# A change to a kernel

A Trainium2 kernel in raw Bass. Each change is traced through the code before it is run; then its result is given, and at the end why.

## The inputs

From the reference program:

~~~python
D_MODEL = 1024
BATCH = 1
SEQ = 256
DEPTH = 1
ATTN_HEADS = 8
ATTN_KV_HEADS = 2
ATTN_GROUP = ATTN_HEADS // ATTN_KV_HEADS
ATTN_HEAD_DIM = 64
ATTN_WIDTH = ATTN_HEADS * ATTN_HEAD_DIM
KV_WIDTH = ATTN_KV_HEADS * ATTN_HEAD_DIM
WINDOW = 128
ATTN_BLOCK = 128
HGRN_HEADS = 4
HGRN_DK = 128
HGRN_DV = 128
HGRN_WIDTH = HGRN_HEADS * HGRN_DK
HGRN_V_WIDTH = HGRN_HEADS * HGRN_DV
HGRN_CHUNK = 32
N_BRANCHES = 2
IN_WIDTH = ATTN_WIDTH + 2 * KV_WIDTH + 2 * HGRN_WIDTH + 2 * HGRN_V_WIDTH + N_BRANCHES * D_MODEL
PEER_HEADS = 8
PEER_N_KEYS = 128
PEER_N_EXPERTS = PEER_N_KEYS * PEER_N_KEYS
PEER_KEY_DIM = 128
PEER_TOPK = 16
PEER_TOKEN_BLOCK = 128
EPS = 1e-6
MASK_VALUE = -1e30
N_MEM = 256
D_MIX = D_MODEL
D_A = D_MIX // 4
D_B = D_MIX // 4
D_C = D_MIX // 2
H_A = 4
H_B = 4
H_C = 4
DH_A = D_A // H_A
DH_B = D_B // H_B
DH_C = D_C // H_C
CHUNK = 128
CONV_B = 31
CONV_C = 4
CONV_F = 3
N_XHEADS = 4
DH_X = D_MODEL // N_XHEADS
D_FF = ((8 * D_MODEL // 3 + 255) // 256) * 256
def setup_inputs(seed=0):
    out = dict(first_inputs(seed))
    for name, value in second_inputs(seed + 1).items():
        if name != "x":
            out[name + "_2"] = value
    return out
def setup_inputs(seed=0):
    import zlib
    import numpy as np
    out = dict(_drawn_inputs(seed))
    spreads = {}
    factors = {'hgrn_lb_logits': 3.351,
     'norm_mix_g_2': 2.989,
     'b_igate_2': 64.0,
     'ln_a_g_2': 8.0,
     'ln_a_b_2': 8.0,
     'conv_b_b_2': 4.061,
     'gn_b_g_2': 8.0,
     'gn_b_b_2': 8.0,
     'conv_c_b_2': 3.574,
     'hn_c_g_2': 7.824,
     'skip_c_2': 8.0,
     'norm_x_g_2': 8.0,
     'norm_mem_g_2': 8.0,
     'norm_ffn_g_2': 11.962,
     'conv_f_b_2': 17.227,
     'final_g_2': 7.844}
    for name, (base, spread) in spreads.items():
        noise = np.random.default_rng([zlib.crc32(name.encode()), seed]).standard_normal(out[name].shape)
        drawn = base * np.exp(spread * noise) if base else spread * noise
        out[name] = __import__('jax').numpy.asarray(drawn.astype(out[name].dtype))
    for name, factor in factors.items():
        out[name] = (out[name] * factor).astype(out[name].dtype)
    return out
~~~

## The kernel

This version passes the check below. Parts that the changes do not touch are left out, as marked.

~~~python
from contextlib import ExitStack
import numpy as np
import concourse.bass as bass
from concourse import mybir
ALU = mybir.AluOpType
ACT = mybir.ActivationFunctionType
F32 = mybir.dt.float32
F32R = mybir.dt.float32r
BF16 = mybir.dt.bfloat16
F16 = mybir.dt.float16
U32 = mybir.dt.uint32
I32 = mybir.dt.int32
AX = mybir.AxisListType.X
P = 128
D = 1024
T = 256
TB = 2
KD = D // P
DFF = 2816
EPS = 1e-6
LN_EPS = 1e-5
NEG = -1e30
UNIT = 1024
NRAW = 4
NSPL = 3
OB = 8
OP = OB // 2
GATE_UP = 2.0 ** 15
NG = 32
NJ = P // NG
NPK = P // NJ
TD = T - NG
NGRP = TD // OB
EARLY = 10
# ... lines 35 to 41 stand in the diff
MEM_AT = 81
GATHERS = {}
for _g, _u in enumerate(DOT_AT + [P + _n for _n in ACC_AT]):
    GATHERS.setdefault(max(_u - 5, REP_AT), []).append(_g)
STREAMS = [
    ("w_in_t", 18),
    ("w_in_hi", 4),
    ("w_in_g", 16),
    ("w_ap", 4),
    ("w_hp", 4),
    ("w_out", 8),
    ("w_pq", 16),
    ("u", 128),
    ("v", 128),
    ("w_xk", 6),
    ("w2_t", 8),
    ("w2_o", 4),
    ("w2_v", 2),
    ("w2_u", 2),
    ("w_xv", 8),
    ("w2_out", 8),
    ("w_xk2", 2),
# ... lines 64 to 91 left out
BASE, NU = {}, 0
for _name, _k in STREAMS:
    BASE[_name] = NU
    NU += _k
def pair_table():
# ... lines 97 to 104 left out
    for name, a, b, size, by in stages:
        first[name] = len(last)
        for u in range(a, b, size):
            n[by] += 1
            last.append(BASE[name] + u + size - 1)
            freed.append((by, n[by]))
# ... lines 111 to 120 left out
def low_table():
    out, n = [], {"lo_dve": 0, "lo_pool": 0}
    for i in range(NU):
        by = "lo_pool" if on_pool(i) else "lo_dve"
        n[by] += 1
        out.append((by, n[by]))
# ... lines 127 to 138 left out
NBEST = sum(BEST_OF)
# ... lines 140 to 147 left out
hd_pe hd_act hd_dve hd_pool mask xv_ev cr_pe cr_act cr_dve
ff_a ff_c ff_g ff_h ff_lo
own_act own_dve own_pool zeros x_sq hi_half lo_half lo_first f_xd f_act hd_mask
pk_idx pk_rep pk_used pk_act v_tile v_b v_sum v_tr u_low u_join u_sum u_even ident_r x_g
# ... lines 152 to 160 left out
        self.lists, self.marks = [[], [], [], []], set()
    def step(self, n=1):
        for _ in range(n):
# ... lines 164 to 177 left out
def build(nc, x, mem, wdram, keep_d, con0_d, con1_d, con2_d, keys_d, w2c_d, gf_d, gf2_d,
          gffn_d, utab, out):
    ctx = ExitStack()
    with ctx:
# ... lines 182 to 185 left out
        banks = [ctx.enter_context(nc.psum_tensor(f"bank{i}", [P, 512], F32)) for i in range(8)]
# ... lines 187 to 314 left out
        best = a2(30976, 128)
        posu = a2(31104, 384)
        posf = a2(31488, 256)
        bex = scw[:, 256:384]
        sel_i = [scw[:, 0:128], scw[:, 128:256]]
        acts = t3(A2[:, 0:P * TD], P)
        hrep = a2(31744, 1024)
        pk_acc = hrep
        pk_idx = small[:, 16:16 + NPK].bitcast(U32)
        pk_gate, pk_dot, pk_co, pk_f = (small[:, o:o + NPK] for o in (48, 80, 112, 144))
        def pk_slot(g):
            return g % 3 if g < EARLY else 3 + g % 3
        def pk_buf(g):
            return a2((26112, 27136, 16896, 28672, 29696, 30720)[pk_slot(g)], 1024)
        def pk_landed(g):
            return s_pick[pk_slot(g)], 16 * ((g if g < EARLY else g - EARLY) // 3 + 1)
        def both_cuts(n):
            z, o = (first_cut, n * T) if n < 2 else (hT, n % 8 * T)
            return t3(z[:, :], 2)[:, :, o:o + TD]
        def cut(part, n):
            return both_cuts(n)[:, part, :]
        u_part = first_cut[:, 3 * T:3 * T + TD]
# ... lines 337 to 345 stand in the diff
            return (s["ev_act"], PAIR_FREED[PAIR["u"] + n // 2][1]) if n % 2 else (s["u_even"], n // 2 + 1)
        v_banks = (0, 1, 2, 3, 5, 6, 4, 4)
        out_banks = ((7, 0), (1, 2))
        def v_cols(k):
            return 256 if k == KD - 1 else 0
        memx = a3(0, 2048)
        mscr = a3(2048, 2048)
        yT = two(sub(R3, 0, 2048), 8)
        mT = two(sub(R3, 2048, 4096), 8)
        assert 8192 + at0 + 2048 <= TD * 70 and 8192 + at0 + 4096 <= TD * 79
        C2 = pick(A3, 0, OFF2)
        gfin = A3[:, NCON2:NCON2 + D]
        wc = A3[:, NCON2 + D:NCON2 + D + 1536].rearrange("p (q h e) -> p q h e", q=3, h=4)
        kT2 = t3(memx, 8)
        v2 = mscr
        scr3 = a3(4096, 2048)
        vT = t3(a3(6144, 2048), 8)
        vb = t3(a3(8192, 1536), 6)
        x_sq = a3(10240, 4096)
        xg_sum, xg_mean, xg_rstd = small[:, 8:12], small[:, 12:14], small[:, 14:16]
        hm = a3(4096, 1024)
        hm2 = a3(5120, 1024)
# ... lines 368 to 400 left out
        p2 = t4(a3(8192, 2048), 4, 2)
# ... lines 402 to 414 left out
        def pe_program(e):
            free = [None] * 8
            side, mid = Side(), Side()
            pair = [0]
            def use(b):
                if free[b]:
                    e.wait_ge(*free[b])
                free[b] = None
# ... lines 423 to 428 left out
            def tr(o, i):
                k = i.shape[0]
                return e.transpose(o, i, ident[0:k, 0:k])
# ... lines 432 to 439 left out
            def norm_pe(j, src, bks=(0, 1, 2, 3), spins=(0, 0)):
                for b in range(TB):
                    if spins[b]:
                        spin(spins[b], 7)
                    for k2 in range(4):
# ... lines 445 to 447 left out
                        for kk in range(2):
                            ins = tr(banks[bks[k2]][:, (kk * 2 + b) * P:(kk * 2 + b + 1) * P],
# ... lines 450 to 453 left out
            def norm_tile(j, src, b, k):
# ... lines 455 to 460 left out
                ins = tr(banks[k % 4][:, o:o + P], src[:, b * D + k * P:b * D + (k + 1) * P])
                if b:
                    ins.then_inc(s["n_tr"], 1)
            def first_head(src, spins):
                def tile(b, k):
# ... lines 466 to 471 left out
                    ins = tr(banks[k % 4][:, o:o + P], src[:, b * D + k * P:b * D + (k + 1) * P])
# ... lines 473 to 507 left out
            def norm_head(j, src, u0, spins):
                for b in range(TB):
# ... lines 510 to 535 left out
            def lin_T(u0, units, src, K, first=None, after=None, steps=(1,), c0=0):
                per = KD // K
                for u in range(units):
                    i = u0 + u
                    wv = [z.rearrange("p (n k c) -> p n k c", n=per, k=K) for z in unit(i)]
                    for j in range(per):
                        n = u * per + j
                        q = pair[0]
                        bk = 4 + q % 3
                        if n % 2 == 0:
                            use(bk)
                        for k in range(K):
                            if n == 0 and first:
                                first(k)
                            ins = three(banks[bk][:, (n % 2) * 256:(n % 2 + 1) * 256 - c0], [z[:, j, k, :] for z in wv],
                                        [z[:, k, c0:T] for z in src], k == 0, k == K - 1)
                            if 2 * (j * K + k + 1) == KD:
                                mid.step()
                        if n % 2:
                            by, n_ev = PAIR_FREED[q]
                            free[bk] = (s[by], n_ev)
                            pair[0] += 1
                    ins.then_inc(s["w"], 1)
                    if after:
                        after(u)
                    side.step(steps[(i + 1) % len(steps)])
# ... lines 562 to 566 left out
            def wide(u0, u1, steps=(1,)):
                both = t4(hT[:, :], 2, KD)
                for u in range(u0, u1):
# ... lines 570 to 573 left out
                    for k in range(KD):
                        if k == JOIN_AT and u and u - 1 not in ADDED:
# ... lines 576 to 578 left out
                        if 2 * (k + 1) == KD:
                            mid.step()
                    ins.then_inc(s["w"], 1)
                    free[4 + u % 3] = u_freed(u)
                    pair[0] += u % 2
                    side.step(steps[(i + 1) % len(steps)])
            def lin_A(u0, src, K, N, bks, ready, pair=True, split=None):
# ... lines 586 to 596 left out
                for u in range(units - 2 if pair else units):
# ... lines 598 to 600 left out
                    mid.step()
# ... lines 602 to 637 left out
            def attention(blk):
# ... lines 639 to 653 left out
                for kv in range(2):
                    for a in range(blk + 1):
# ... lines 656 to 658 left out
                        for q in range(4):
                            ins = tr(banks[g][:, q * P:(q + 1) * P], Ev[:, 4 * kv + q, a * P:(a + 1) * P])
# ... lines 661 to 684 left out
            def hgrn_inner(z):
# ... lines 686 to 688 left out
                for q in range(2):
                    for b in range(TB):
# ... lines 691 to 701 left out
            def hgrn_mid():
                e.wait_ge(s["hg_dve"], 9)
                for b in range(TB):
                    use(b)
                    for h in range(4):
                        ins = tr(banks[b][:, h * P:(h + 1) * P], h_kd[:, h * T + b * P:h * T + (b + 1) * P])
# ... lines 708 to 721 left out
            def hgrn():
# ... lines 723 to 725 left out
                for b in range(TB):
# ... lines 727 to 729 left out
                                 q_s[:, h * T + b * P:h * T + (b + 1) * P])
                    ins.then_inc(s["hg_pe"], 1)
                    free[2 + b] = (s["hg_dve"], 11 + b)
                mid.lists[0].append(hgrn_mid())
                yield
                for n in (0, 2, 4, 6):
                    hgrn_rec(n)
                    yield
                hgrn_inner(1)
                yield
                hgrn_out(3)
                hgrn_out(4)
                yield
                hgrn_out(7)
                free[7], free[3] = (s["hg_dve"], 20), (s["hg_dve"], 21)
                yield
                yield
                yield
                for z in range(2):
                    e.wait_ge(s["hg_act"], 8 + z)
                    use(1 + z)
                    mm(banks[1 + z][:, :], C1("mean128"), h_sq[:, z * 512:(z + 1) * 512]).then_inc(s["hg_pe"], 1)
# ... lines 752 to 758 stand in the diff
                for q, z in enumerate([sel_i[0], sel_i[1], bex]):
# ... lines 760 to 766 stand in the diff
                o2 = og[:, :].rearrange("p (m j i r) -> p m j i r", m=OP, j=2, r=2)
                for g in range(NGRP):
                    G = NGRP * half + g
                    bk = gate_bank(half, g)
                    yield
                    e.wait_ge(s["g_og"], G + 1)
                    use(bk)
                    for q in range(OB):
                        for j in range(2):
                            ins = mm(banks[bk][:, q * 64:(q + 1) * 64], o1[:, q // 2, :, q % 2], o2[:, q // 2, j, :, q % 2],
                                     j == 0, j == 1)
                    ins.then_inc(s["g_pe"], 1)
                    free[bk] = (s["g_mul"], G + 1)
                    yield
            def mem_norm():
                for _ in range(4 + 2 + 2):
                    yield
                for k2 in range(4):
                    use(7)
                    for b in range(TB):
                        e.wait_ge(s["n_scaled"], SCALED[2] + 4 * b + k2 + 1)
                        for kk in range(2):
                            ins = tr(banks[7][:, (kk * 2 + b) * P:(kk * 2 + b + 1) * P],
# ... lines 790 to 799 left out
            def gate_rows():
# ... lines 801 to 812 left out
                for c in range(2):
                    tr(banks[1][:, c * 4:c * 4 + 4], Rr[:, c * P:(c + 1) * P])
                    tr(banks[1][:, 8 + c * 4:12 + c * 4], emm[:, c * P:(c + 1) * P])
                tr(banks[1][:, 16:20], t0[:, P:T]).then_inc(s["gr_pe"], 1)
                free[1] = (s["gr_dve"], 5)
                yield
            def mixer_a():
# ... lines 820 to 824 left out
                for h in range(4):
                    for b in range(TB):
# ... lines 827 to 864 left out
            def mixer_c():
# ... lines 866 to 878 left out
                for b in range(TB):
# ... lines 880 to 889 left out
                mid.lists[0].append(mask_mid())
# ... lines 891 to 894 left out
                    for h in (2 * j, 2 * j + 1):
                        for c in range(2):
                            o = (h % 2) * 256 + c * P
                            ins = mm(banks[j][:, o:o + P], kTm[:, h, c * P:(c + 1) * P], qTm[:, h, c * P:(c + 1) * P])
                    ins.then_inc(s["hd_pe"], 1)
                    free[j] = (s["hd_dve"], j + 1)
                head_mask(0).then_inc(s["hd_pe"], 1)
                yield
                e.wait_ge(s["hd_pool"], 1)
                for j in range(2):
                    e.wait_ge(s["hd_act"], 6 + 2 * j)
                    use(2 + j)
                    for h in (2 * j, 2 * j + 1):
                        ins = mm(banks[2 + j][:, (h % 2) * 129:(h % 2) * 129 + 129], ksc[:, h, :], vn1[:, 0, h, :])
                    ins.then_inc(s["hd_pe"], 1)
                    free[2 + j] = (s["hd_act"], 9 + j)
                yield
                for h in range(4):
                    e.wait_ge(s["hd_dve"], h // 2 + 1)
                    e.wait_ge(s["hd_act"], 9 + h // 2)
                    use(h)
                    for c in range(2):
# ... lines 917 to 923 stand in the diff
                    e.wait_ge(s["hd_dve"], 10 + 2 * j)
                    use(2 + j)
                    for h in (2 * j, 2 * j + 1):
                        for c in range(2):
                            o = (h % 2) * 256 + c * P
# ... lines 929 to 935 stand in the diff
            def cross_scores(h2, b):
                e.wait_ge(s["ev_act"], PAIR_FREED[PAIR["w_xq"] + 2 * h2 + 1][1])
                use(b)
                pb = t3(banks[b][:, :], 2)
                for q in range(2):
                    for k in range(2):
                        ins = mm(pb[:, q, :], qT2[:, 2 * (2 * h2 + q) + k, b * P:(b + 1) * P],
                                 kT2[:, 2 * (2 * h2 + q) + k, :], k == 0, k == 1)
                ins.then_inc(s["cr_pe"], 1)
                free[b] = (s["cr_act"], 6 * h2 + b + 1)
# ... lines 946 to 951 stand in the diff
                        yield
                    mid.lists[0].append(cross_mid(h2))
# ... lines 954 to 969 stand in the diff
                        use(i)
                        for j in range(2):
                            for a in range(2):
                                ins = mm(banks[i][:, j * 256:(j + 1) * 256],
                                         v2[:, a * D + (2 * h + j) * P:a * D + (2 * h + j + 1) * P],
                                         pT2[:, a, h, :], a == 0, a == 1)
                        ins.then_inc(s["cr_pe"], 1)
                        free[i] = (s["cr_dve"], 6 * h2 + 5 + i)
                        side.marks.add(f"o{h}")
                    yield
            e.wait_ge(s["zeros"], 1)
            first_head(scr, (15, 0, 1))
            lin_T(BASE["w_in_t"] + 2, 2, hTs, KD)
            e.wait_ge(s_con1, 16)
            i = BASE["w_in_t"] + 4
            use(6)
            wv = [t3(z, KD) for z in unit(i)]
            for k in range(KD):
                ins = three(banks[6][:, 0:256], [z[:, k, :] for z in wv], [z[:, k, :] for z in hTs], k == 0, k == KD - 1)
            ins.then_inc(s["w"], 1)
            wv = [t3(z, KD) for z in unit(i + 1)]
            for b in range(TB):
# ... lines 992 to 999 left out
            side.lists[1].append(hgrn())
# ... lines 1001 to 1014 left out
            for b in range(TB):
# ... lines 1016 to 1026 left out
            wide(62, G_DENSE)
            side.lists[0] += [gates(0), gates(1)]
            wide(G_DENSE, NWIDE)
# ... lines 1030 to 1040 left out
            def turn(k):
                e.wait_ge(*((s["v_sum"], k + 1) if k < 6 else (s["v_b"], 7)))
                for b in range(TB):
# ... lines 1044 to 1046 left out
                    ins = tr(banks[bk][:, k % 4 * P:(k % 4 + 1) * P], vT[:, k, b * P:(b + 1) * P])
                ins.then_inc(s["v_tr"], 1)
            for n in range(126):
# ... lines 1050 to 1059 left out
                if n == MEM_AT:
                    side.lists[0].append(mem_norm())
# ... lines 1062 to 1080 left out
            for h in range(2):
                for b in range(TB):
# ... lines 1083 to 1087 left out
            mid.lists[0].append(last_turns())
            side.lists[0].append(bridge())
# ... lines 1090 to 1093 left out
            side.lists[2].append(gate_rows())
            lin_T(BASE["w2_t"], 2, hTs, KD, normed(3))
            lin_T(BASE["w2_t"] + 2, 2, hTs, KD)
            side.lists[0].append(mixer_b())
            side.lists[1].append(mixer_c())
# ... lines 1099 to 1101 left out
            for i in range(2):
                wv = [t3(z, 4) for z in unit(BASE["w2_v"] + i)]
                for b in range(TB):
# ... lines 1105 to 1114 left out
            side.lists[2].append(mixer_a())
            lin_T(BASE["w2_u"], 2, hTs, KD)
            for i in range(2):
                bks = ((4, 5), (6, 7))[i]
                lin_A(BASE["w_xv"] + 4 * i, mT, KD, 512, bks, lambda k: None, False)
                for b in range(TB):
# ... lines 1121 to 1132 left out
            side.lists[0].append(norm_x())
            lin_T(BASE["w_xk2"], 2, mT, KD)
            side.drain()
            side.lists[0].append(cross())
            lin_T(BASE["w_xq"], 8, hTs, KD, normed(4))
            def head_ready(k):
                h = k // 2
                side.until(f"o{h}")
                e.wait_ge(s["cr_dve"], 6 * (h // 2) + 5 + h % 2)
# ... lines 1142 to 1145 left out
        def act_program(e):
# ... lines 1147 to 1149 left out
            def act(o, i, func, **kw):
                return e.activation(o, i, func, **kw)
# ... lines 1152 to 1166 left out
            def residual_squares(r, scratch, blocks=range(TB)):
# ... lines 1168 to 1197 left out
            def lin_T(u0, units, evict, after=None, per=1, steps=(1,)):
                for u in range(units):
                    i = u0 + u
                    hi(i + 2)
                    if (u + 1) * per % 2 == 0:
                        q = pair[0]
                        e.wait_ge(s["w"], i + 1)
                        evict((u + 1) * per - 2, t3(banks[4 + q % 3][:, :], 2))
                        pair[0] += 1
                    if after:
                        after(u)
                    side.step(steps[(i + 1) % len(steps)])
# ... lines 1210 to 1248 left out
            def hgrn():
# ... lines 1250 to 1265 left out
                for b in range(TB):
# ... lines 1267 to 1314 left out
            def cut_acts(n):
# ... lines 1316 to 1320 left out
                act(cut(0, n), acts[:, n, :], ACT.Copy).then_inc(s["ca_hi"], 1)
            def mem_norm():
                e.wait_ge(s_mem, 32)
                e.wait_ge(s["ca_lo"], 79)
                for b in range(TB):
# ... lines 1326 to 1403 left out
            def mixer_c():
# ... lines 1405 to 1420 left out
                for b in range(TB):
# ... lines 1422 to 1430 left out
                    e.wait_ge(*((s["hd_pe"], 3), (s["hd_mask"], 1))[h // 2])
                    for c in range(2):
                        o = (h % 2) * 256 + c * P
                        ins = act(Em[:, h, c, :], banks[2 + h // 2][:, o:o + P], ACT.Exp, scale=-1.0,
                                  bias=Rc[:, 4 * c + h:4 * c + h + 1])
                    ins.then_inc(s["hd_act"], 1)
                e.wait_ge(s["mc_act"], 11)
                for h in range(4):
                    e.wait_ge(s["hd_act"], h + 1)
                    act(ksc[:, h, :], knm[:, h, :], ACT.Copy, scale=Em[:, h, 0, P - 1:P]).then_inc(s["hd_act"], 1)
                yield
                for j in range(2):
                    e.wait_ge(s["hd_pe"], 4 + j)
                    act(cn[:, 2 * j:2 * j + 2, :], t3(banks[2 + j][:, 0:258], 2), ACT.Copy).then_inc(s["hd_act"], 1)
                yield
                for h in range(4):
                    e.wait_ge(s["hd_pe"], 6 + h)
                    act(comb[:, h, :], banks[h][:, 258:387], ACT.Copy, scale=wic[:, h:h + 1]).then_inc(s["hd_act"], 1)
                yield
                yield
                yield
                e.wait_ge(s["hd_dve"], 8)
# ... lines 1453 to 1459 stand in the diff
                    act(yT[0][:, 4 + 2 * j:6 + 2 * j, :], xcT[:, 2 * j:2 * j + 2, :], ACT.Copy).then_inc(s["hd_act"], 1)
                yield
                side.marks.update(("y_c0", "y_c1"))
                yield
            def cross():
                for h2 in range(2):
                    while pair[0] - PAIR["w_xq"] < 2 * (h2 + 1):
                        yield
                    for b in range(TB):
                        g = 2 * h2 + b
                        nm, sm_ = sx[:, 8 * g + 2:8 * g + 4], sx[:, 8 * g + 4:8 * g + 6]
                        e.wait_ge(s["cr_dve"], 6 * h2 + 2 * b + 1)
                        for q in range(2):
                            ins = act(p2[:, g, q, :], t3(banks[b][:, :], 2)[:, q, :], ACT.Exp, bias=nm[:, q:q + 1],
                                      scale=1.0 / 16.0, accum_out=sm_[:, q:q + 1])
                        ins.then_inc(s["cr_act"], 1)
                        yield
                    for b in range(TB):
                        e.wait_ge(s["cr_pe"], 6 * h2 + 3 + b)
                        act(pT2[:, :, 2 * h2:2 * h2 + 2, b * P:(b + 1) * P], t4(banks[2 + b][:, :], 2, 2), ACT.Copy
                            ).then_inc(s["cr_act"], 1)
                    yield
                    for i in range(2):
                        h = 2 * h2 + i
                        e.wait_ge(s["cr_pe"], 6 * h2 + 5 + i)
                        act(oT2[0][:, 2 * h:2 * h + 2, :], t3(banks[i][:, :], 2), ACT.Copy).then_inc(s["cr_act"], 1)
# ... lines 1486 to 1518 left out
            side.lists[1].append(hgrn())
            lin_T(BASE["w_in_t"] + 14, 4, lambda n, pb: take_in(n + 8, pb))
            lin_A(BASE["w_in_hi"], 4, 2, pair=False)
            for b in range(TB):
# ... lines 1523 to 1527 left out
            side.lists[2].append(late_gates())
            lin_T(BASE["w_in_g"], 16, take_gate)
            def after_dve(n, pb):
                pass
# ... lines 1532 to 1542 left out
            hi(BASE["w_pq"] + 1)
            norm_hi_tiles(1, "g_ffn")
            act(ident_r[:, :], ident, ACT.Copy).then_inc(s["ident_r"], 1)
            lin_T(BASE["w_pq"], 16, copy_to(qT))
            for b in range(TB):
                for g in range(4):
                    e.wait_ge(s["sc_pe"], 4 * b + g + 1)
                    act(sc_store[b][:, g * 512:(g + 1) * 512], banks[g][:, :], ACT.Copy).then_inc(s["sc_act"], 1)
            def gelu(n0):
                def f(n, pb):
                    if TD * (n0 + n + 2) > 15872:
                        e.wait_ge(s["rt_dve"], 8)
                    if TD * (n0 + n + 2) > 16896:
                        e.wait_ge(s["pk_used"], EARLY)
                    act(acts[:, n0 + n:n0 + n + 2, :], pb[:, :, 0:TD], ACT.Gelu).then_inc(s["ev_act"], 1)
                return f
            def rep_h(u):
                if REP_AT < u < REP_AT + NJ:
                    q = slice(NG * (u - REP_AT), NG * (u - REP_AT + 1))
                    e.wait_ge(s["pk_rep"], 1)
                    act(hrep[q, :], hrep[0:NG, :], ACT.Copy).then_inc(s["pk_rep"], 1)
            side.lists[0] += [routing(0), routing(1)]
            def take_low(n):
# ... lines 1566 to 1571 stand in the diff
                if n:
                    e.wait_ge(s["u_join"], joined(n))
                e.wait_ge(s["w"], BASE["u"] + n + 1)
                act(u_part, banks[4 + n % 3][:, 0:TD], ACT.Copy).then_inc(s["u_low"], 1)
            def place(n):
                if TD * (n + 1) > 15872:
                    e.wait_ge(s["rt_dve"], 8)
                if TD * (n + 1) > 16896:
                    e.wait_ge(s["pk_used"], EARLY)
                return acts[:, n, :]
            def take_high(n, func):
                pair[0] += n % 2
                if n not in ADDED:
                    e.wait_ge(s["u_join"], joined(n + 1))
                    act(place(n), banks[4 + n % 3][:, TD:2 * TD], func).then_inc(s["ev_act" if n % 2 else "u_even"], 1)
                elif func == ACT.Gelu:
                    take_sum(n)
            def take_sum(n):
                e.wait_ge(*u_summed(n))
                act(acts[:, n, :], acts[:, n, :], ACT.Gelu).then_inc(s["ev_act" if n % 2 else "u_even"], 1)
            late = None
            for u in range(P):
                if 0 < u <= NWIDE:
                    take_low(u - 1)
                if late is None:
                    hi(BASE["u"] + u + 2)
                if u == 0:
                    own(act(small[:, 251:252], mhalf, ACT.Gelu))
                if 2 <= u < NWIDE + 2:
# ... lines 1601 to 1607 stand in the diff
                    rep_h(u)
                    side.step(U1_STEPS[(BASE["u"] + u + 1) % len(U1_STEPS)])
                    if u == 61:
                        side.drain()
                    continue
                if u == 126:
                    cut_acts(0)
                    cut_acts(1)
                side.step()
            e.wait_ge(s["w"], BASE["u"] + P)
            gelu(NWIDE)(0, t3(banks[4 + pair[0] % 3][:, :], 2))
            pair[0] += 1
            e.wait_ge(s["pk_used"], NPK)
            act(pk_co, pk_dot, ACT.Gelu).then_inc(s["pk_act"], 1)
            for n in range(128):
                if n == 125:
                    cut_acts(127)
                if n < 127:
                    hi(BASE["v"] + n + 2)
                if n == 62:
                    side.drain()
                if n != 125:
# ... lines 1630 to 1633 left out
                if n == MEM_AT:
                    side.lists[0].append(mem_norm())
# ... lines 1636 to 1640 left out
            side.lists[0].append(bridge())
# ... lines 1642 to 1654 left out
            def take2(n0):
                def f(n, pb):
                    n += n0
                    dst, func = ((aT, ACT.Copy) if n < 2 else (gT, ACT.Sigmoid) if n < 4 else
                                 (xcT[:, n - 4:n - 2, :], ACT.Copy) if n < 8 else
                                 (ocT[:, n - 8:n - 6, :], ACT.Sigmoid) if n < 12 else (uT, ACT.Gelu))
                    act(dst, pb, func).then_inc(s["ev_act"], 1)
                return f
            side.lists[2].append(gate_rows())
            lin_T(BASE["w2_t"], 2, take2(0))
            lin_T(BASE["w2_t"] + 2, 2, take2(2))
            side.lists[0].append(mixer_b())
            side.lists[1].append(mixer_c())
# ... lines 1668 to 1672 left out
            act(vg, banks[4 + pair[0] % 3][:, :], ACT.Gelu).then_inc(s["ev_act"], 1)
            pair[0] += 1
            side.step()
            side.lists[2].append(mixer_a())
            lin_T(BASE["w2_u"], 2, take2(12))
            for i in range(2):
                lin_A(BASE["w_xv"] + 4 * i, 4, pair=False)
                for b in range(TB):
# ... lines 1681 to 1691 left out
            side.lists[0].append(norm_x())
            lin_T(BASE["w_xk2"], 2, copy_to(kT2, 6))
            side.drain()
            side.lists[0].append(cross())
# ... lines 1696 to 1707 left out
            def ffn_rest(u):
                if u % 2 == 0 and 2 <= u < 46:
# ... lines 1710 to 1712 left out
                    act(gF[:, z:z + T], cF[:, z:z + T], ACT.Gelu, bias=K_("cfb", j, j + 1)).then_inc(s["ff_g"], 1)
                elif u % 2 and 3 <= u < 47:
# ... lines 1715 to 1727 left out
            for b in range(TB):
# ... lines 1729 to 1734 left out
        def dve_program(e):
# ... lines 1736 to 1830 left out
            def lin_T(u0, units, evict=None, before=None, per=1, steps=(1,)):
                for u in range(units):
                    i = u0 + u
                    lo(i + 2)
                    if before:
                        before(u)
                    if (u + 1) * per % 2 == 0:
                        q = pair[0]
                        if evict:
                            e.wait_ge(s["w"], i + 1)
                            evict((u + 1) * per - 2, t3(banks[4 + q % 3][:, :], 2))
                        pair[0] += 1
                    side.step(steps[(i + 1) % len(steps)])
# ... lines 1844 to 1896 left out
            def hgrn():
# ... lines 1898 to 1937 left out
                for b in range(TB):
# ... lines 1939 to 2117 left out
            def pick_u(u):
                if u == REP_AT:
                    e.wait_ge(s_gffn, 16)
                    e.wait_ge(s["r_add"], 4)
                    e.wait_ge(s["n_rstd"], 3)
                    z = hrep[0:NG, :]
                    stt(z, xres[0:NG, 0:D], small[0:NG, 2:3], z, ALU.mult, ALU.mult).then_inc(s["pk_rep"], 1)
                if u in DOT_AT:
                    g = DOT_AT.index(u)
                    if g == 0:
                        e.wait_ge(s["pk_rep"], NJ)
                    e.wait_ge(*pk_landed(g))
                    z = pk_buf(g)
                    stt(z, z, 1.0, hrep, ALU.mult, ALU.mult, accum_out=pk_dot[:, g:g + 1]).then_inc(s["pk_used"], 1)
# ... lines 2132 to 2146 left out
            def gates(half):
# ... lines 2148 to 2168 left out
                def weigh(g):
# ... lines 2170 to 2172 left out
                    sl = acts[:, lo64:lo64 + 64, t:t + OB]
# ... lines 2174 to 2182 left out
            def cut_acts(n):
# ... lines 2184 to 2186 left out
                tt(cut(1, n), acts[:, n, :], cut(0, n).bitcast(F32), ALU.subtract).then_inc(s["ca_lo"], 1)
            def mem_norm():
# ... lines 2189 to 2191 left out
                for b in range(TB):
# ... lines 2193 to 2203 left out
            def bridge():
# ... lines 2205 to 2241 left out
                for b in range(TB):
# ... lines 2243 to 2247 left out
                for b in range(TB):
# ... lines 2249 to 2263 left out
                yield
                yield
                for k2 in range(4):
                    norm_lo(3, "g_mix2", hTs, k2)
            def gate_rows():
                yield
                e.wait_ge(s["gr_pe"], 1)
                own(ts(li, banks[0][0:4, 0:256], C2("bi")[0:4, :], None, ALU.add))
                ts(t0, banks[0][32:36, 0:256], C2("bf")[0:4, :], None, ALU.add).then_inc(s["gr_dve"], 1)
                e.wait_ge(s["gr_dve"], 1)
                own(ts(lf, t0, 0.0, None, ALU.min))
                own(ts(t1, t0, 0.0, None, ALU.max))
                again()
                tt(t1, lf, t1, ALU.subtract).then_inc(s["gr_dve"], 1)
                yield
                yield
                e.wait_ge(s["gr_act"], 1)
                own(tt(lf, lf, t1, ALU.subtract))
                one_row = C2("ones")[0:4, :]
                again()
                for c in range(2):
                    z = slice(c * P, (c + 1) * P)
# ... lines 2286 to 2291 stand in the diff
                    own(e.tensor_tensor_scan(pm[:, z], one_row, Rr[:, z], 0.0 if c == 0 else mm_[:, P - 1:P],
                                             ALU.mult, ALU.max))
                    again()
                    ins = tt(mm_[:, z], bc[:, z], pm[:, z], ALU.add)
                    if c == 0:
                        own(ins)
                    else:
# ... lines 2299 to 2305 stand in the diff
                e.tensor_copy(cols20, banks[1][:, 0:20]).then_inc(s["gr_dve"], 1)
                yield
            def mixer_a():
                e.wait_ge(s["ev_act"], PAIR_FREED[PAIR["w2_v"]][1])
                zs = [(vg[:, b * 256:(b + 1) * 256], stg[:, 16 * b:16 * b + 16]) for b in range(TB)]
                for z, o in zs:
                    own(e.bn_stats(o[:, 0:6], z))
                for z, o in zs:
                    again()
                    own(e.bn_aggr(o[:, 6:8], o[:, 0:6]))
                for z, o in zs:
                    again()
                    ts(o[:, 8:9], o[:, 7:8], LN_EPS, None, ALU.add).then_inc(s["ma_dve"], 1)
                yield
                for b, (z, o) in enumerate(zs):
                    e.wait_ge(s["ma_pool"], b + 1)
                    own(ts(z, z, o[:, 6:7], o[:, 9:10], ALU.subtract, ALU.mult))
                    again()
                    own(tt(z, z, C2("lng"), ALU.mult))
                    again()
                    tt(z, z, C2("lnb"), ALU.add).then_inc(s["ma_dve"], 1)
                yield
                yield
# ... lines 2329 to 2332 left out
                for b in range(TB):
# ... lines 2334 to 2388 left out
            def mixer_c():
# ... lines 2390 to 2430 left out
                own(e.tensor_copy(dn[:, 4:8].unsqueeze(2), comb[:, :, P:P + 1]))
                yield
                again()
                own(stt(hq, dn, -1.0, dn, ALU.mult, ALU.max))
                again()
                own(tt(dn, hq, emc, ALU.max))
                again()
                own(e.reciprocal(dn, dn))
                for h in range(8):
                    own(e.bn_aggr(hmv[:, h, :], hst[:, 6 * h:6 * h + 6]))
                again()
                own(tt(hq, dn, dn, ALU.mult))
                again()
                own(tt(hq, hq, hmv[:, :, 1], ALU.mult))
                again()
                ts(hq, hq, LN_EPS, None, ALU.add).then_inc(s["hd_dve"], 1)
                yield
                e.wait_ge(s["hd_pool"], 2)
                own(tt(hs, dn, hq, ALU.mult))
                again()
                stt(hb, hmv[:, :, 0], -1.0, hs, ALU.mult, ALU.mult).then_inc(s["hd_dve"], 1)
                e.wait_ge(s["hd_dve"], 8)
# ... lines 2453 to 2460 stand in the diff
                    e.wait_ge(s["hd_pe"], 10 + j)
                    for h in (2 * j, 2 * j + 1):
                        own(stt(xcT[:, h, :], banks[2 + j][:, (h % 2) * T:(h % 2 + 1) * T], C2("hng", h, h + 1),
                                xcv[:, h, :], ALU.mult, ALU.add))
                for j in range(2):
                    again()
                    z = xcT[:, 2 * j:2 * j + 2, :]
                    tt(z, z, ocT[:, 2 * j:2 * j + 2, :], ALU.mult).then_inc(s["hd_dve"], 1)
                yield
                yield
                for j in range(2):
                    e.wait_ge(s["hd_act"], 19 + j)
                    y = [a[:, 4 + 2 * j:6 + 2 * j, :] for a in yT]
                    tt(y[1], xcT[:, 2 * j:2 * j + 2, :], y[0].bitcast(F32), ALU.subtract).then_inc(s["hd_dve"], 1)
                side.marks.update(("y_c0", "y_c1"))
                yield
            def cross():
                for h2 in range(2):
                    while pair[0] - PAIR["w_xq"] < 2 * (h2 + 1):
                        yield
                    for b in range(TB):
                        g = 2 * h2 + b
                        mx, nm, sm_, rc = (sx[:, 8 * g + 2 * i:8 * g + 2 * i + 2] for i in range(4))
                        e.wait_ge(s["cr_pe"], 6 * h2 + b + 1)
                        own(e.tensor_reduce(mx, t3(banks[b][:, :], 2), AX, ALU.max))
                        again()
                        ts(nm, mx, -1.0 / 16.0, None, ALU.mult).then_inc(s["cr_dve"], 1)
                        e.wait_ge(s["cr_act"], 6 * h2 + b + 1)
                        own(e.reciprocal(rc, sm_))
                        again()
                        tt(p2[:, g, :, :], p2[:, g, :, :], rc.unsqueeze(2).to_broadcast([P, 2, 256]), ALU.mult
                           ).then_inc(s["cr_dve"], 1)
                        yield
                    yield
                    for i in range(2):
                        h = 2 * h2 + i
                        e.wait_ge(s["cr_act"], 6 * h2 + 5 + i)
                        y = [a[:, 2 * h:2 * h + 2, :] for a in oT2]
                        tt(y[1], t3(banks[i][:, :], 2), y[0].bitcast(F32), ALU.subtract).then_inc(s["cr_dve"], 1)
# ... lines 2500 to 2539 left out
            side.lists[1].append(hgrn())
# ... lines 2541 to 2554 left out
                    e.wait_ge(s["mg_hi"], n // 2)
                    tt(mrg[1][:, n - 2:n, :], ga[:, n - 2:n, :], mrg[0][:, n - 2:n, :].bitcast(F32), ALU.subtract
                       ).then_inc(s["mg_lo"], 1)
            lin_T(BASE["w_ap"], 4, merge_a, per=2)
            side.drain()
            lin_T(BASE["w_hp"], 4, merge_h, per=2)
            merge_lo(8)
            lin_A(BASE["w_out"], 8, hold=True)
            part_norm("w_out", 0, BASE["w_out"] + 8, 1, scr)
            norm_lo_tiles(1, "g_ffn")
            lin_T(BASE["w_pq"], 16)
            e.wait_ge(s["w"], BASE["w_pq"] + 1)
            e.wait_ge(s_rest, 16)
            e.wait_ge(s_tabs, 16)
            own(e.tensor_copy(banks[7][:, 0:16], K_("iota16")))
            own(e.tensor_copy(banks[7][:, 144:160], tabs[:, 0:16]))
            own(e.tensor_copy(t3(iota_b[:, :], P), K_("iota").unsqueeze(2).to_broadcast([P, P, 2])))
            side.lists[0] += [routing(0), routing(1)]
            def add_low(u):
                n = u - 1
                if n in ADDED:
                    e.wait_ge(s["u_low"], n + 1)
                    tt(acts[:, n, :], banks[4 + n % 3][:, TD:2 * TD], u_part2(n), ALU.add).then_inc(s["u_sum"], 1)
# ... lines 2578 to 2584 stand in the diff
            e.wait_ge(s["u_join"], joined(NWIDE))
            cut_acts(1)
            for n in range(128):
                if n == 125:
                    cut_acts(127)
                if n < 127:
                    lo(BASE["v"] + n + 2)
                if n == 112:
                    own(e.memset(vb[:, :, 0:NG], 0.0))
                if n == 62:
                    side.drain()
                if n != 125:
                    cut_acts(n + 2)
                pick_v(n)
                if n == 126:
                    continue
                side.step()
                if n == MEM_AT:
                    side.lists[0].append(mem_norm())
            side.lists[0].append(bridge())
            side.step()
            lin_T(BASE["w_xk"], 6)
            e.wait_ge(s_con2, 16)
# ... lines 2608 to 2613 left out
            side.lists[0].append(gate_rows())
            lin_T(BASE["w2_t"], 2)
            lin_T(BASE["w2_t"] + 2, 2)
            side.lists[1].append(mixer_b())
            side.lists[2].append(mixer_c())
# ... lines 2619 to 2624 left out
            side.lists[3].append(mixer_a())
# ... lines 2626 to 2636 left out
            side.lists[0].append(norm_x())
            lin_T(BASE["w_xk2"], 2)
            side.drain()
            side.lists[0].append(cross())
# ... lines 2641 to 2652 left out
            def ffn_rest(u):
# ... lines 2654 to 2659 left out
                elif u % 2 and 3 <= u < 47:
# ... lines 2661 to 2672 left out
            for b in range(TB):
# ... lines 2674 to 2676 left out
        def pool_program(e):
# ... lines 2678 to 2684 left out
            def rstd(r, blocks=range(TB)):
# ... lines 2686 to 2711 left out
            def mixer_a():
                for b in range(TB):
# ... lines 2714 to 2748 left out
            for n in range(128):
# ... lines 2750 to 2755 left out
                if n == MEM_AT:
                    side.lists[0].append(mem_norm())
            rstd(3)
            for b in range(TB):
# ... lines 2760 to 2767 left out
            side.lists[0].append(mixer_a())
            units(BASE["w2_t"] + 14, 2)
            side.lists[0].append(mixer_c())
# ... lines 2771 to 2778 left out
            for b in range(TB):
# ... lines 2780 to 2783 left out
        def sp_program(e):
# ... lines 2785 to 2818 left out
            for b in range(TB):
# ... lines 2820 to 2832 left out
            for b in range(TB):
# ... lines 2834 to 2969 left out
~~~

## The check

Each version is built for the chip and then run in the instruction-level simulator with its race detector on. The run must end, and the outputs must be finite and agree with the reference within bounds. A version can fail by a data race, a semaphore race, a deadlock, NaN or inf, wrong values, a read of memory that it has not written, or a refusal by the build. The simulator fills memory that was never written with NaN and refuses most reads of bytes that still belong to an earlier tile.

## Change 1, to the kernel above

~~~diff
--- before.py
+++ after.py
@@ -35,7 +35,7 @@
 G_DENSE = 70
 NWIDE = 126
 JOIN_AT = 4
-ADDED = range(2, 50)
+ADDED = tuple(range(4, 16)) + tuple(range(28, 40)) + tuple(range(54, 66))
 REP_AT = 51
 DOT_AT = [55 + 3 * g // 2 for g in range(EARLY)] + [71 + 2 * (14 * g // 11) for g in range(NPK - EARLY)]
 ACC_AT = [57 + 2 * g for g in range(NPK)]
@@ -337,9 +337,9 @@
         def u_part2(n):
             return og[:, 2 * TD * (n % 2):2 * TD * (n % 2 + 1)].bitcast(F32)
         def joined(n):
-            return sum(i not in ADDED for i in range(n))
+            return n - sum(i < n for i in ADDED)
         def u_summed(n):
-            return (s["u_sum"], n - ADDED[0] + 1)
+            return (s["u_sum"], sum(i <= n for i in ADDED))
         def u_freed(n):
             if n in ADDED:
                 return u_summed(n)
@@ -752,7 +752,7 @@
                     free[1 + z] = (s["hg_dve"], 22 + z)
                 yield
             def routing(b):
-                for _ in range(22):
+                for _ in range(23):
                     yield
                 e.wait_ge(s["rt_dve"], 4 * b + 2)
                 use(b)
@@ -760,7 +760,7 @@
                     ins = tr(banks[b][:, q * P:(q + 1) * P], z)
                 ins.then_inc(s["rt_pe"], 1)
                 free[b] = (s["rt_dve"], 4 * b + 3)
-                for _ in range(4):
+                for _ in range(3):
                     yield
             def gates(half):
                 o1 = t4(oh1[:, :], OP, P)
@@ -917,7 +917,7 @@
                         mm(banks[h][:, 129 * c:129 * c + 129], Em[:, h, c, :], vn1[:, c, h, :])
                     mm(banks[h][:, 258:387], qTm[:, h, P:T], cn[:, h, :]).then_inc(s["hd_pe"], 1)
                     free[h] = (s["hd_act"], 15 + h)
-                for _ in range(4):
+                for _ in range(5):
                     yield
                 for j in range(2):
                     e.wait_ge(s["hd_act"], 16 + 2 * j)
@@ -929,7 +929,6 @@
                             ins = tr(banks[2 + j][:, o:o + P], hn[:, h, c, :])
                     ins.then_inc(s["hd_pe"], 1)
                     free[2 + j] = (s["hd_dve"], 13 + j)
-                yield
                 yield
                 side.marks.update(("y_c0", "y_c1"))
                 yield
@@ -946,6 +945,18 @@
             def cross_mid(h2):
                 cross_scores(h2, 0)
                 yield
+            def cross_turn(h2, b):
+                e.wait_ge(s["cr_dve"], 6 * h2 + 2 * b + 2)
+                use(2 + b)
+                for a in range(2):
+                    for q in range(2):
+                        ins = tr(banks[2 + b][:, (2 * a + q) * P:(2 * a + q + 1) * P],
+                                 p2[:, 2 * h2 + b, q, a * P:(a + 1) * P])
+                ins.then_inc(s["cr_pe"], 1)
+                free[2 + b] = (s["cr_act"], 6 * h2 + 3 + b)
+            def cross_turn_mid(h2):
+                cross_turn(h2, 1)
+                yield
             def cross():
                 for h2 in range(2):
                     while pair[0] - PAIR["w_xq"] < 2 * (h2 + 1):
@@ -954,16 +965,12 @@
                     yield
                     cross_scores(h2, 1)
                     yield
-                    for b in range(TB):
-                        e.wait_ge(s["cr_dve"], 6 * h2 + 2 * b + 2)
-                        use(2 + b)
-                        for a in range(2):
-                            for q in range(2):
-                                ins = tr(banks[2 + b][:, (2 * a + q) * P:(2 * a + q + 1) * P],
-                                         p2[:, 2 * h2 + b, q, a * P:(a + 1) * P])
-                        ins.then_inc(s["cr_pe"], 1)
-                        free[2 + b] = (s["cr_act"], 6 * h2 + 3 + b)
-                    yield
+                    cross_turn(h2, 0)
+                    later = cross_turn_mid(h2)
+                    mid.lists[0].append(later)
+                    yield
+                    for _ in later:
+                        pass
                     for i in range(2):
                         h = 2 * h2 + i
                         e.wait_ge(s["cr_act"], 6 * h2 + 4)
@@ -1453,7 +1460,7 @@
                 for h in range(4):
                     act(hn[:, h, 0, :], banks[h][:, 0:P], ACT.Identity, scale=hs[:, h:h + 1], bias=hb[:, h:h + 1]
                         ).then_inc(s["hd_act"], 1)
-                for _ in range(3):
+                for _ in range(4):
                     yield
                 for j in range(2):
                     e.wait_ge(s["hd_dve"], 13 + j)
@@ -1566,6 +1573,8 @@
                 if n in ADDED:
                     if n - 2 in ADDED:
                         e.wait_ge(*u_summed(n - 2))
+                    elif n > ADDED[2]:
+                        e.wait_ge(*u_summed(max(i for i in ADDED if i < n and i % 2 == n % 2)))
                     e.wait_ge(s["w"], BASE["u"] + n + 1)
                     act(u_part2(n), banks[4 + n % 3][:, 0:TD], ACT.Copy).then_inc(s["u_low"], 1)
                     return
@@ -1601,7 +1610,11 @@
                     take_high(u - 2, ACT.Copy if "exp" in side.marks else ACT.Gelu)
                 if late is not None:
                     hi(BASE["u"] + u + 2)
-                    take_sum(late)
+                    if late in ADDED:
+                        take_sum(late)
+                    else:
+                        e.wait_ge(*u_freed(late))
+                        act(acts[:, late, :], acts[:, late, :], ACT.Gelu)
                 late = u - 2 if "exp" in side.marks else None
                 side.marks.discard("exp")
                 if u < 62:
@@ -2286,6 +2299,7 @@
                     own(e.tensor_tensor_scan(bc[:, z], one_row, lf[:, z], 0.0, ALU.mult, ALU.add))
                 again()
                 own(tt(Rr, li, bc, ALU.subtract))
+                yield
                 for c in range(2):
                     z = slice(c * P, (c + 1) * P)
                     again()
@@ -2299,7 +2313,6 @@
                         ins.then_inc(s["gr_dve"], 1)
                 again()
                 ts(t0[:, P:T], pm[:, P:T], -1.0, mm_[:, P - 1:P], ALU.mult, ALU.add).then_inc(s["gr_dve"], 1)
-                yield
                 for _ in range(3):
                     yield
                 e.wait_ge(s["gr_pe"], 2)
@@ -2453,8 +2466,8 @@
                 for h in range(4):
                     ts(hn[:, h, 1, :], comb[:, h, 0:P], hs[:, 4 + h:5 + h], hb[:, 4 + h:5 + h], ALU.mult, ALU.add
                        ).then_inc(s["hd_dve"], 1)
-                yield
-                yield
+                for _ in range(3):
+                    yield
                 e.wait_ge(s["ev_act"], PAIR_FREED[PAIR["w2_o"] + 1][1])
                 e.wait_ge(s["mc_act"], 15)
                 for j in range(2):
@@ -2578,7 +2591,7 @@
                 pick_u(u)
             lin_T(BASE["u"], 62, before=add_low, steps=U1_STEPS)
             side.drain()
-            lin_T(BASE["u"] + 62, G_DENSE - 62, before=lambda u: pick_u(u + 62))
+            lin_T(BASE["u"] + 62, G_DENSE - 62, before=lambda u: add_low(u + 62))
             side.lists[0] += [gates(0), gates(1)]
             lin_T(BASE["u"] + G_DENSE, P - G_DENSE, before=lambda u: pick_u(u + G_DENSE))
             cut_acts(0)
~~~

### Trace

1. Hunks in order.
 - `ADDED` goes from 2..49 to 4..15, 28..39 and 54..65.
 - `joined` and `u_summed` become counts over `ADDED`.
 - PE `routing`: 22+4 yields become 23+3.
 - PE `mixer_c`: 4 yields become 5 before the `hn` transposes, one fewer after.
 - PE `cross`: the transposes for b=1 (bank 3, `cr_pe`) move into a `mid` generator.
 - ACT `mixer_c`: 3 yields become 4.
 - ACT `take_low`: a new wait on `u_sum`.
 - ACT main loop: a `late` branch for units not in `ADDED`.
 - DVE `gate_rows`: one yield moves ahead of the `pm` loop.
 - DVE `mixer_c`: 2 yields become 3.
 - DVE units 62..69 call `add_low` instead of `pick_u`.

2. Counts. Does `u_summed` match DVE's increments? DVE adds in ascending n, one `u_sum` each. `sum(i <= n for i in ADDED)` gives 1 at n=4, 12 at 15, 13 at 28, 24 at 39, 25 at 54, 36 at 65. `joined(n)` is n minus the added units below n: 4 at n=16, 90 at n=126. It still counts the units not in `ADDED` below n, which is what PE joins under `u - 1 not in ADDED`. Both agree.

3. Does every added unit get its DVE add? The first `lin_T` runs u=0..61, so n=-1..60. The second now runs `add_low(u + 62)` for 62..69, so n=61..68. The added units 61..65 fall there; without that hunk they would be missed. `add_low` ends in `pick_u(u)`, so the picks still happen once per u. From 70 only `pick_u` runs, with no added unit left.

4. Reuse of the two `u_part2` halves. ACT writes half n%2, DVE reads it. At n=4 and 5, n-2 is outside `ADDED` and `n > ADDED[2]` is n>6, so there is no wait; this is the first use of each half by added units. n=6 waits for u_summed(4)=1. n=28 takes the elif: largest even below 28 is 14, value 11. n=29 takes 15, value 12. n=54 takes 38, value 23; n=55 takes 39, value 24. Each is the previous reader of that half.
 The halves lie in `og`, now used until n=65. The printed PE gates are queued after `wide(62, G_DENSE)`, and DVE's gates after its unit-69 trip, so DVE's add for 65 at u=66 precedes them in queue order. The writer of `og` inside the gates, and any other use of it during units 50..65, is left out.

5. `u_part`, the single buffer of units not in `ADDED`. Unit 16 waits for `joined(16)`=4: the joins of 0..3, the last earlier readers. PE joins unit 15 not at all and unit 16 inside unit 17. `u_low` is still incremented for every n, so DVE's `n + 1` holds.

6. Bank release. PE writes bank 4+u%3 and frees it by `u_freed(u)`. For unit 57 the earlier holder is 54, freed by `u_sum` 25, which DVE posts at u=55. For unit 19 the holder is 16, freed by `u_even` >= 9. Evens 0..16 are nine increments, each made once by `take_high` or `take_sum`. A deferred added unit is summed one trip later, before the next unit of its parity, so the counts rise in order.

7. The `late` branch. If `exp` is marked and unit u-2 is not in `ADDED`, `take_high` copies the bank into `acts` and increments. On the next trip ACT waits for `u_freed(late)`, its own copy's completion, then applies Gelu in place with no increment. Adding an increment would have shifted the count; leaving it out matches one per unit. Is the read of `acts[:, late, :]` ordered? By that wait. Later `ev_act` increments come behind it on ACT's queue, which the Trainium skill's PSUM page calls strict FIFO. The gates' own wait for `acts` is left out.

8. DVE at units 54..65 also has picks. At u=55 the order is `lo`, add of 54, then the dot waiting for `pk_rep` and a gather. Could the gather wait for PE? PE at unit 57 needs the add of 54 and the low half of 57, both before that dot; unit 58 needs the add of 55 and its low half, both at u=56. The add tightens nothing on PE. ACT's `rep_h(54)` sits behind `take_high(52)`, an ordinary unit. ACT at 57 needs the add of 55, from DVE's u=56. No cycle. `acts` up to unit 65 ends at 224*66=14784, below 15872, so the missing `place` waits are not needed. The add has one PSUM and one SBUF input, legal.

9. Routing on PE. The transposes come one side step later, and the total of 26 is unchanged. DVE blocked at step u has already made the add of u-1, and the low half of u+2 is GpSimd's there, so PE can go on past unit u. The counterpart yields on DVE and ACT are left out.

10. `cross`, h2=0. PE's pair test passes at the end of unit 3. Scores 0 go mid unit 4, scores 1 at its end, `cross_turn(0,0)` at the end of 5, `cross_turn(0,1)` mid unit 6, and the products at its end. `cr_pe` stays 1,2,3,4,5,6. If `mid` has not run, `for _ in later` issues it before the products; if it has run, that loop only finishes the generator.
 Cycle? ACT at step 5 waits for `cr_pe` 3 and 4, so now for PE mid unit 6. That needs `cr_dve` 4, from DVE's step 4, which needs ACT's exps of steps 3 and 4, and the halves of unit 6, which DVE's lead shows are made at trip 4. Pair (4,5) is evicted before ACT's step. No loop.
 For h2=1 the same falls in `w_xo` units 0..2, where k needs only heads 0 and 1 if each unit holds one k; the exhausting loop also covers an earlier `until`. Bank 3 is taken by `use(3)` and freed by `cr_act`.

11. `mixer_c`. PE's transposes, DVE's wait for `hd_pe` 10+j, and ACT's wait for `hd_dve` 13+j each move by one step, so their relative order is unchanged. PE's marks stay where they were, while ACT's and DVE's come a step later. The consumers' real waits are on semaphores; the code that asks for the marks is left out.

12. `gate_rows`. DVE steps: `Rr` at step 4, then `pm`, `mm_` and `t0` at step 5 instead of 4, `cols20` at step 8 as before. `again()` still stands before the first scan, so `Rr` is finished. Values and `gr_dve` counts keep their order. Could ACT at step 4 be waiting for the third `gr_dve`? Then DVE's trip for step 5 would first want a low half whose high half ACT makes on its next trip. ACT's `gate_rows` is left out, so this stays open and is not taken as a fault.

13. Weighing. Nothing printed closes a cycle or leaves an access unordered. The riskiest new access is ACT's reuse of the `og` halves across the gaps in `ADDED`, closed by `e.wait_ge(*u_summed(max(...)))`. The remaining doubt is a deadlock from the shifted yields. The forecast is a pass.

Verdict before the run: it passes the check (chance of passing: 75 in 100).

### Result

The version passed the check. It also gave the right result on a Trainium2 chip.

## Why change 1 passed

A near version deadlocked:

~~~text
DeadlockException: Deadlock detected!
simulate(): machine quiescent with 50 timeline(s) still parked — deadlock:
  core 0 I-13033: parked on SemWait { wait: SyncWait { sync_type: semaphore, id: 100, ant_name: Some("s_hi"), wait_mode: sem_ge_imm, wait_value: Some(137), wait_reg: None }, receive_overhead_ns: 7 }
  core 0 I-16333: parked on SemWait { wait: SyncWait { sync_type: semaphore, id: 196, ant_name: Some("s_u_sum"), wait_mode: sem_ge_imm, wait_value: Some(32), wait_reg: None }, receive_overhead_ns: 8 }
[cut]
~~~

From that version to this one:

~~~diff
--- before.py
+++ after.py
@@ -2592,5 +2592,5 @@
             lin_T(BASE["u"], 62, before=add_low, steps=U1_STEPS)
             side.drain()
-            lin_T(BASE["u"] + 62, G_DENSE - 62, before=lambda u: pick_u(u + 62))
+            lin_T(BASE["u"] + 62, G_DENSE - 62, before=lambda u: add_low(u + 62))
             side.lists[0] += [gates(0), gates(1)]
             lin_T(BASE["u"] + G_DENSE, P - G_DENSE, before=lambda u: pick_u(u + G_DENSE))
~~~

The change could most easily have broken where added units now run past 61. The first DVE `lin_T` covers u = 0..61, and `add_low(u)` handles `n = u - 1`, so it adds only up to unit 60. By then `u_sum` has reached 12 + 12 + 7 = 31. Units 61..65 are still in `ADDED`. The line `before=lambda u: add_low(u + 62)` covers n = 61..68, so it supplies their five increments, to 36, and still calls `pick_u`.

The near version called only `pick_u` there. Its message shows one instruction parked on `s_u_sum` at 32, which is exactly `u_summed(61)`. The message does not name the waiter's engine. Printed code that waits for this value includes ACT's `take_sum(61)`, `take_low(63)` and PE's reuse of unit 61's bank.

The `s_hi` wait for 137 is likely the consequence. If the streams are numbered in the printed order and `hi` increments once per unit, 137 is u = 66, which ACT makes on trip 64, behind a wait for 32. The body of `hi` is left out.

The rule comes from the code and the message: a wait for a count that no remaining instruction supplies never ends.

The trace in hindsight. Step 3 decided it: "The first `lin_T` runs u=0..61, so n=-1..60", and without the hunk 61..65 "would be missed". The near run confirms this, with 31 adds made and 32 awaited. 

Step 13 named the `og` reuse as the riskiest access; the near run instead shows the missing adds that step 3 had closed. The pass settles, for the simulator, step 12's open question about ACT's `gate_rows` and step 13's doubt about shifted yields: no deadlock arose. Steps 4, 7, 9, 10, 11 and 12 rested partly on left-out lines; step 10 also assumed one k per unit of `w_xo`.

To carry over. When a set of unit indices is moved to a later range, check that the loops which post that set's semaphore increments together cover it up to the last index, including the offset `n = u - 1`, and compare the final count with each wait.
